# A change to a kernel

A Trainium2 kernel in raw Bass. Each change is traced through the code before it is run; then its result is given, and at the end why.

## The inputs

From the reference program:

~~~python
D_MODEL = 1024
BATCH = 1
SEQ = 256
DEPTH = 1
DEC_BATCH = 8
DEC_SEQ = 4
PAST_LEN = 2048
PAGE_SIZE = 128
LRU_WIDTH = D_MODEL
LRU_HEADS = 16
LRU_HEAD_DIM = LRU_WIDTH // LRU_HEADS
CONV_WIDTH = 4
LRU_C = 8.0
POOL_WIDTH = D_MODEL
POOL_WINDOWS = (2, 4, 8, 16)
POOL_GROUPS = len(POOL_WINDOWS)
POOL_GROUP_DIM = POOL_WIDTH // POOL_GROUPS
POOL_BUF = max(POOL_WINDOWS) - 1
N_EXPERTS = 32
TOP_K = 4
D_EXPERT = D_MODEL
SWIGLU_LIMIT = 7.0
SWIGLU_ALPHA = 1.702
PLE_DIM = 256
EPS = 1e-6
IN_COLS = LRU_WIDTH + POOL_WIDTH + 2 * D_MODEL
kernel_name = "hybrid_rglru_pool_moe_decode_step"
~~~

The reference program's inputs, by name, type and shape:

~~~text
x_prompt: float32 [1, 256, 1024]
x_sample: float32 [8, 4, 1024]
p_prompt: float32 [1, 1, 256, 256]
p_sample: float32 [1, 8, 4, 256]
state_lru_h: float32 [1, 8, 1024]
state_conv: float32 [1, 8, 3, 1024]
state_pool: float32 [1, 8, 15, 1024]
g_mix: float32 [1, 1024]
w_in: float32 [1, 1024, 4096]
conv_w: float32 [1, 4, 1024]
conv_b: float32 [1, 1024]
w_rg_a: float32 [1, 16, 64, 64]
b_rg_a: float32 [1, 1024]
w_rg_x: float32 [1, 16, 64, 64]
b_rg_x: float32 [1, 1024]
lru_lambda: float32 [1, 1024]
pool_w: float32 [1, 4, 256, 256]
pool_scale: float32 [1, 1024]
w_proj_a: float32 [1, 1024, 1024]
w_proj_b: float32 [1, 1024, 1024]
w_out: float32 [1, 1024, 1024]
g_moe: float32 [1, 1024]
w_router: float32 [1, 1024, 32]
b_router: float32 [1, 32]
w_gate_up: float32 [1, 32, 1024, 2048]
b_gate_up: float32 [1, 32, 2048]
w_down: float32 [1, 32, 1024, 1024]
b_down: float32 [1, 32, 1024]
g_ple: float32 [1, 1024]
w_ple_gate: float32 [1, 1024, 1024]
w_ple: float32 [1, 256, 1024]
g_ple_post: float32 [1, 1024]
g_final: float32 [1024]
~~~

## The kernel

This version passes the check below. Parts that the changes do not touch are left out, as marked.

~~~python
from contextlib import ExitStack
import concourse.bass as bass
from concourse import mybir
ALU = mybir.AluOpType
ACT = mybir.ActivationFunctionType
AX = mybir.AxisListType
F32 = mybir.dt.float32
BF16 = mybir.dt.bfloat16
I32 = mybir.dt.int32
U32 = mybir.dt.uint32
P = 128
D = 1024
KC = D // P
SEQ = 256
DB, DS = 8, 4
NTOK = SEQ + DB * DS
TT = 3
# ... lines 18 to 20 left out
PB = 15
# ... lines 22 to 26 left out
NE = 32
TOPK = 4
CAP = 64
PASSES = -(-NTOK // CAP)
NCH = NE * PASSES
LIMIT, ALPHA = 7.0, 1.702
XA_W = (CONV - 1) + SEQ + DB * (CONV - 1 + DS)
XC_W = XA_W - (CONV - 1)
XB_W = PB + SEQ + DB * (PB + DS)
SLOTS = 8
# ... lines 37 to 40 left out
CHUNK = {("gate", 0): (0, 3, 0), ("gate", 1): (0, 3, 1), ("hT", 1): (0, 3, 2),
         ("up", 0): (1, 3, 0), ("up", 1): (1, 3, 1), ("out", 1): (1, 3, 2),
# ... lines 43 to 49 stand in the diff
LAST = NE - 4
# ... lines 51 to 57 stand in the diff
QUARTERS, QW = 4, D // 4
GATE_LOADS, SMALL_LOADS = 4, 3
GU_PIECES, PIECES = KC // 2, KC // 2 + 2
QUAD_PIECES = 4 * PIECES
# ... lines 62 to 65 left out
V_GMIX, V_CW, V_CB, V_BRA, V_BRX, V_LAM, V_PS, V_GMOE, V_GPLE = 0, 8, 40, 48, 56, 64, 72, 80, 88
# ... lines 67 to 69 left out
def held_before(n):
    if n in AHEAD:
        return max((k for k in AHEAD if k < n and AHEAD[k] == AHEAD[n]), default=None)
    at = ring_turn(n) - SLOTS
    return next((k for k in range(n) if k not in AHEAD and ring_turn(k) == at), None)
def tail_place(n):
    return MOE_SLOT[(n - EXTRAS) % SLOTS]
def front_pieces():
    uses, turn = [0] * SLOTS, {}
    for w, j, s in FRONT:
        turn[(w, j)] = (s, uses[s])
# ... lines 81 to 91 left out
def plan_psum():
    turns, uses = {}, [0] * 8
    ring, at = [0, 1, 2, 7], [0]
    def take(name, bank=None):
# ... lines 96 to 98 left out
        turns[name] = (bank, uses[bank])
# ... lines 100 to 106 left out
    at[0] = 1
# ... lines 108 to 137 left out
        bank = 4 + (0 if last else i % 4)
        turns[name] = (bank, uses[bank] + 2 * LATE_QUAD * 2 + late_uses[2][bank] + (1 if last else 0))
# ... lines 140 to 147 left out
def chunk_turn(kind, m, s):
    bank, uses, first = CHUNK[kind, s]
# ... lines 150 to 154 left out
def hybrid_layer(nc, x_prompt, x_sample, p_prompt, p_sample, state_lru_h, state_conv, state_pool,
# ... lines 156 to 160 left out
    turns, bank_uses, late_uses = plan_psum()
    ctx = ExitStack()
    with ctx:
        def sb(name, shape, dt=F32):
            return ctx.enter_context(nc.sbuf_tensor(name, shape, dt))
        def sem(name):
            return ctx.enter_context(nc.semaphore(name))
        ps = ctx.enter_context(nc.psum_tensor("ps", [P, 8, 512], F32))
        ring = sb("ring", [P, SLOTS, KC, 512])
        x_tok = sb("x_tok", [P, TT, D])
# ... lines 171 to 174 left out
        before = sb("before", [P, P], BF16)
# ... lines 176 to 188 left out
        gain_pairs = sb("gain_pairs", [P, KC])
# ... lines 190 to 198 left out
        x_quarters = sb("x_quarters", [P, QW])
# ... lines 200 to 221 left out
        flat_x = x_tok[:].rearrange("p t d -> p (t d)")
# ... lines 223 to 229 left out
        flat_w = work[:].rearrange("p a b -> p (a b)")
# ... lines 231 to 233 left out
        W = KC * NTOK
        xg = flat_w[:, 0:2 * KC * CAP].rearrange("p (i c s) -> p c i s", i=2, c=KC)
        gate = flat_w[:, 1024:1536]
        up = flat_w[:, 1536:2048]
        sg = flat_w[:, 3 * W:3 * W + 512]
        hT = sg.rearrange("p (c s) -> p c s", s=CAP)
        ple = flat_w[:, W:W + 3 * D].rearrange("p (t d) -> p t d", t=TT)
        state_z = flat_w[:, W:W + 2 * D].rearrange("p (i d) -> p i d", i=2)
# ... lines 242 to 249 stand in the diff
        bias_parts = flat_w[:, W + 3 * D:W + 3 * D + 3 * D // 2].bitcast(BF16)
        o_pair = flat_w[:, 3 * W + 512:3 * W + 512 + D]
        hT_of = [o_pair[:, 0:512].rearrange("p (c s) -> p c s", s=CAP), hT]
        sel_w = flat_w[:, 3 * W + 1536:3 * W + 1920].rearrange("p (t s) -> p t s", t=TT)
        sel_wT = flat_w[:, 3 * W + 1920:3 * W + 2304].rearrange("p (t s) -> p t s", t=TT)
        free_rows = flat_w[:, 4 * W:4 * W + 2 * D]
        square_row = flat_w[:, 4 * W:4 * W + D]
# ... lines 257 to 260 left out
        sel = [flat_w[:, at:at + 2 * CAP] for at in (4 * W + 2 * D, 4 * W + 2 * D + 2 * CAP, 2 * D)]
# ... lines 262 to 271 left out
        landed = [sem(f"ring_landed{s}") for s in range(SLOTS)]
        filled = [sem(f"psum_filled{b}") for b in range(8)]
        emptied = [sem(f"psum_emptied{b}") for b in range(8)]
        x_landed = [sem(f"x_landed{t}") for t in range(TT)]
        extra_landed = [sem(f"extra_landed{x}") for x in range(EXTRAS)]
# ... lines 277 to 282 stand in the diff
        gates_landed = sem("gates_landed")
        small_landed = sem("small_landed")
# ... lines 285 to 317 left out
        t_landed = sem("tail_weights_landed")
        p_landed = sem("p_landed")
# ... lines 320 to 326 stand in the diff
        x1_copied = sem("x1_copied")
        sel_w_ready = sem("sel_w_ready")
# ... lines 329 to 355 left out
        def whole_piece(q):
            return ring[:, MOE_SLOT[q], :, :].rearrange("p a b -> p (a b)")
        def place(Q, i, q):
            at = STREAM.index((i, q))
            if isinstance(Q, int) and Q < OPENING:
                return ring_turn(Q * QUAD_PIECES + at) % SLOTS, ring_turn(Q * QUAD_PIECES + at) // SLOTS
            at -= EXTRAS
            return at % SLOTS, Q * (QUAD_PIECES // SLOTS) + at // SLOTS
        def extra_piece(Q, i, q):
            n = Q * QUAD_PIECES + STREAM.index((i, q)) if isinstance(Q, int) else None
            if n not in AHEAD:
                return None
            return AHEAD[n], sum(AHEAD[k] == AHEAD[n] for k in AHEAD if k < n)
        def wait_expert_piece(eng, Q, i, q):
# ... lines 370 to 379 stand in the diff
            return slice(32 * q, 32 * q + 32)
        def tile_columns(t, h):
            return slice(512 * h, 512 * h + 512) if t < TT - 1 else slice(0, QW)
        def wait_filled(eng, name):
            bank, turn = turns[name]
            eng.wait_ge(filled[bank], turn + 1)
            return bank
        def wait_read(eng, name):
            bank, turn = turns[name]
            eng.wait_ge(emptied[bank], turn + 1)
        def gathered_block(bank, c):
            return ps[:, bank, (c % 4) * P:(c % 4) * P + P].rearrange("p (i s) -> p i s", i=2)
        def begin_chunk(eng, kind, m, s):
            bank, turn = chunk_turn(kind, m, s)
            eng.wait_ge(emptied[bank], turn + bank_uses[bank])
            return bank
        def chunk_filled(eng, kind, m, s):
            bank, turn = chunk_turn(kind, m, s)
            eng.wait_ge(filled[bank], turn + (bank_uses[bank] + 1))
            return bank
        def chunk_read(eng, kind, m, s):
            bank, turn = chunk_turn(kind, m, s)
            eng.wait_ge(emptied[bank], turn + (bank_uses[bank] + 1))
        def pair_bank(t, h):
            return B_Y[2 * t + h] if t < TT - 1 else B_Y[-1]
        def sums_before(bank, m, late, final=False):
# ... lines 406 to 411 left out
        def wait_tail_filled(eng, name):
            bank, turn = tail_turns[name]
            eng.wait_ge(t_filled[bank], turn + 1)
            return bank
        def wait_tail_read(eng, name):
            bank, turn = tail_turns[name]
            eng.wait_ge(t_emptied[bank], turn + 1)
        class Chain:
            def __init__(self, eng, s):
                self.eng, self.s, self.n = eng, s, 0
            def __call__(self, ins):
                ins.then_inc(self.s, 1)
                self.n += 1
                return self.n
            def need(self, n):
                self.eng.wait_ge(self.s, n)
# ... lines 428 to 433 left out
        def load_vectors(eng, part):
            for at, v in shares[part]:
                rows = v.rearrange("a (c p) -> (a c) p", p=P) if v is not conv_w \
                    else v.rearrange("a k (c p) -> (a k c) p", p=P)
                eng.dma_start(raw_vec[at:at + rows.shape[0], :], rows).then_inc(vec_landed[part], 16)
        block = ctx.enter_context(nc.Block())
        @block.sync
        def _(sp):
            def piece(dst_slot, src):
                return sp.dma_start(ring[:, dst_slot, :, :], src.rearrange("(k p) c -> p k c", p=P))
            def front_piece_used(w, j):
                bank, turn = turns[last_product(w, j)]
                sp.wait_ge(filled[bank], turn + 1)
            for t in range(2):
                sp.dma_start(x_tok[:, t, :], x_prompt[0, P * t:P * t + P, :]).then_inc(x_landed[t], 16)
            sp.dma_start(x_tok[0:32, 2, :], x_sample.rearrange("b t d -> (b t) d")).then_inc(x_landed[2], 16)
# ... lines 450 to 455 left out
            for w, j, s in FRONT[1:]:
                if (w, j) == ("in", 1):
# ... lines 458 to 463 left out
                    sp.wait_ge(hist_landed, 16 * 3)
                    sp.dma_start(poolw[:], pool_w[0].rearrange("g (k p) c -> p g k c", p=P)).then_inc(small_landed, 16)
                    sp.dma_start(wrouter[:], w_router[0].rearrange("(k p) e -> p k e", p=P)).then_inc(small_landed, 16)
                    sp.dma_start(brouter[:], b_router[0:1, :].partition_broadcast(P)).then_inc(small_landed, 16)
# ... lines 468 to 473 left out
            def piece_used(i, q, quads):
                if q == GU_PIECES - 1 or q == PIECES - 1:
                    chunk_filled(sp, "up" if q < GU_PIECES else "out", quads * 2 + i // 2, i % 2)
                else:
                    sp.wait_ge(piece_used_up[q], quads * 4 + (i + 1))
            def ring_place_used(quads, at):
                later, holder = divmod(at + QUAD_PIECES - SLOTS, QUAD_PIECES)
                i, q = STREAM[holder]
                piece_used(4 * later + i, q, quads)
            def expert_piece(r, q, e):
# ... lines 484 to 488 left out
                sp.dma_start(whole_piece(r), src).then_inc(piece_landed[r], 16)
# ... lines 490 to 494 left out
            def piece_rows(n):
                quads, at = divmod(n, QUAD_PIECES)
                i, q = STREAM[at]
                e = 4 * quads + i
                if q < GU_PIECES:
                    return w_gate_up[0, e, 2 * P * q:2 * P * q + 2 * P, :].rearrange("(p k) c -> p (k c)", k=2)
                rows = 4 * P * (q - GU_PIECES)
                return w_down[0, e, rows:rows + 4 * P, :].rearrange("(p k) c -> p (k c)", k=4)
            def extra_rows(n, k, dst):
                sp.dma_start(dst, piece_rows(n)[:, D * k:D * k + dst.shape[1]]).then_inc(extra_landed[AHEAD[n]], 16)
            def extra_pieces():
                sp.wait_ge(bias_cast, BIAS_PARTS)
                sp.wait_ge(merged_ready, KC)
                extra_rows(SLOTS, 0, flat_u[:, 0:2 * D])
# ... lines 509 to 524 stand in the diff
                    extra_rows(n, 3, one)
                    return
                later, at = divmod(n, QUAD_PIECES)
                i, q = STREAM[at]
                expert_piece(ring_turn(n) % SLOTS, q, 4 * later + i)
            wait_filled(sp, ("gate", 3, 3))
            wait_filled(sp, ("pool", PG - 1, 1))
            sp.wait_ge(h_scanned, PG)
            sp.wait_ge(mult_ready, PG)
            wait_read(sp, ("z", 15))
# ... lines 535 to 547 left out
            sp.wait_ge(passes_ready, 1)
# ... lines 549 to 558 left out
            for t in range(2):
                sp.wait_ge(y_ready, t + 1)
                sp.dma_start(y_prompt[0, P * t:P * t + P, :], y_tok[:, t, :]).then_inc(y_stored, 16)
            sp.wait_ge(y_ready, TT)
            for q in range(QUARTERS):
                sp.dma_start(y_sample.rearrange("b t d -> (b t) d")[:, QW * q:QW * q + QW],
                             y_tok[own_quarter(q), 2, 0:QW]).then_inc(y_stored, 16)
            sp.wait_ge(y_stored, 16 * (2 + QUARTERS))
        @block.gpsimd
        def _(pool):
# ... lines 569 to 594 left out
            for t in range(2):
                pool.dma_start(x_tok[:, t, :], x_prompt[0, P * t:P * t + P, :]).then_inc(x_back, 16)
            for q in range(QUARTERS):
                pool.dma_start(x_quarters[own_quarter(q), :],
                               x_sample.rearrange("b t d -> (b t) d")[:, QW * q:QW * q + QW]).then_inc(x_back, 16)
# ... lines 600 to 634 left out
            pool.wait_ge(g_last_landed, 16 * (1 + QUARTERS))
# ... lines 636 to 639 left out
        def _(pe):
            def begin(name):
                bank, turn = turns[name]
                if turn:
                    pe.wait_ge(emptied[bank], turn)
                return bank
# ... lines 646 to 652 left out
            def wait_piece(w, j):
                s, turn = piece_turn[(w, j)]
# ... lines 655 to 701 left out
            def spread_factors():
# ... lines 703 to 708 left out
                mm.then_inc(filled[b], 1)
            def turn_histories():
                pe.wait_ge(hist_landed, 16 * 3)
                for i in range(3):
# ... lines 713 to 716 left out
                    mm.then_inc(filled[b], 1)
            seen = set()
            for n, c in enumerate(z_order()):
# ... lines 720 to 726 left out
                if n == HIST_BEHIND:
                    pe.wait_ge(vec_landed[1], 16 * len(shares[1]))
                    b = begin("vec1")
                    turn_block(b, 0, raw_vec[0:NVEC, :], NVEC).then_inc(filled[b], 1)
                    turn_histories()
                p, g = gates_behind(n), pool_behind(n)
                if p is not None:
# ... lines 734 to 736 left out
                    for i in range(2):
                        for q in range(2):
                            own = slice(64 * q, 64 * q + 64)
# ... lines 740 to 761 left out
            def turn_residual(t, h):
# ... lines 763 to 766 left out
                mm.then_inc(filled[b], 1)
            logits_bank = begin("logits")
            def router_logits(t):
# ... lines 770 to 777 left out
                mm.then_inc(filled[logits_bank] if t == TILES[-1] else logits_ready, 1)
            def out_block(half, t, ks, b):
# ... lines 780 to 782 left out
                if KC - 1 in ks:
                    mm.then_inc(filled[b], 1)
# ... lines 785 to 787 left out
            quarter_products(b, range(KC), out_rows[2],
                             lambda k, q: out_weights[q // 2][k][:, QW * (q % 2):QW * (q % 2) + QW], merged=True) \
                .then_inc(filled[b], 1)
            out_half(0, 0)
            turn_residual(2, 0)
            pe.wait_ge(fold_set, 1)
            pe.wait_ge(squares[1], 1)
            b = begin(("sum", 1))
            quarter_sums(1, b).then_inc(filled[b], 1)
# ... lines 797 to 818 left out
            ranks = begin("rank_ahead")
            for_quarters(ps[:, ranks, TT * NE:TT * NE + NE], expert_col[0:32, 0:32])
            tile_ranks(ranks, 2, [])
# ... lines 822 to 838 stand in the diff
            router_logits(1)
            gather_ahead(range(1, 4)).then_inc(filled[inputs_ahead], 1)
            pe.wait_ge(member_ready, 3)
            b = begin("rank")
            tile_ranks(b, 1, [2, 0])
            for t in range(TT):
                mm = pe.matmul(ps[:, b, TT * NE:TT * NE + NE], ones[:], member[:, t, :],
                               start=(t == 0), stop=(t == TT - 1))
            mm.then_inc(filled[b], 1)
            def turn_state(i, src):
                for h in range(2):
                    b = begin(("state", i, h))
                    for c in range(4):
                        mm = turn_block(b, c * P, src[:, 4 * h + c, :], P, DB + 1 if i == 2 else TAIL)
                    mm.then_inc(filled[b], 1)
            def turn_tails():
# ... lines 855 to 858 left out
                for t in range(TT):
# ... lines 860 to 862 left out
                    mm.then_inc(filled[b], 1)
            def embed():
# ... lines 865 to 871 left out
                mm.then_inc(filled[b], 1)
                for h in range(2):
                    b = begin(("spread", h))
                    pe.matmul(ps[:, b, :], iota_slot[0:1, 0:1].to_broadcast([1, P]),
                              g_post_row[:, 512 * h:512 * h + 512], start=True, stop=True).then_inc(filled[b], 1)
                for t, h in HALVES:
# ... lines 878 to 881 left out
                    else:
                        b = begin(("ple", t, h))
                        quarter_products(b, range(2), rows, lambda k, q: wple[:, k, QW * q:QW * q + QW]) \
                            .then_inc(filled[b], 1)
            def half(g):
                return slice(g * CAP, g * CAP + CAP)
            def gather(m, late):
# ... lines 889 to 904 stand in the diff
                for j, block in enumerate(h_blocks):
                    mm = pe.transpose(ps[:, b, j * P:j * P + P], block, ident[:])
                mm.then_inc(filled[b], 1)
            h_fours = up.rearrange("p (c k) -> p k c", k=4)
# ... lines 909 to 915 left out
            def gather_last_tile(c0):
                b = begin(("xg", c0))
# ... lines 918 to 935 stand in the diff
                        pe.wait_ge(emptied[b], inputs_gathered(b, m, late))
                    q = k // 2
                    if i % 2 == 1 and k == 2:
                        turn_hidden(m, 0)
                    if k % 2 == 0:
                        blocks = wait_expert_piece(pe, Q, i, q)
                    for kind, at in (("gate", 0), ("up", 1)):
                        b = CHUNK[kind, i % 2][0]
                        for g in range(2):
                            mm = pe.matmul(ps[half(g), b, :], xg[:, k, i % 2, :],
                                           blocks[2 * (k % 2) + at][:, 512 * g:512 * g + 512],
                                           start=False, stop=(k == KC - 1))
                        if k == KC - 1:
# ... lines 949 to 954 stand in the diff
                for k in range(4):
                    for g in range(2):
# ... lines 957 to 959 left out
                mm.then_inc(piece_used_up[GU_PIECES] if j == 0 else filled[b], 1)
            def add_pair(m, late, final=False):
# ... lines 962 to 964 left out
                for t, h in HALVES[-1:] + HALVES[:-1]:
# ... lines 966 to 973 left out
                    mm.then_inc(filled[bank], 1)
# ... lines 975 to 982 left out
            def turn_pair_weights(m):
# ... lines 984 to 987 left out
                mm.then_inc(filled[B_S], 1)
            def quad(Q, late, embeds=False, last=False):
                for j in range(2):
                    m, i = Q * 2 + j, 2 * j
                    first = isinstance(m, int) and m == 0
                    later = 2 if embeds and j == 1 else late
# ... lines 994 to 999 left out
                    if embeds and j == 1:
                        pe.wait_ge(squares[2], TT)
                        b = begin(("sum", 2))
                        quarter_sums(2, b).then_inc(filled[b], 1)
# ... lines 1004 to 1037 left out
            def begin_tail(name):
                bank, turn = tail_turns[name]
                if turn:
                    pe.wait_ge(t_emptied[bank], turn)
# ... lines 1042 to 1073 left out
        def _(act):
# ... lines 1075 to 1091 left out
            nc.scalar.copy(rstd_row, ps[:, b, 0:NTOK]).then_inc(emptied[b], 1)
            act.wait_ge(lam_abs, 1)
            nc.scalar.activation(lam[:, 2, :], lam[:, 1, :], ACT.Exp, scale=-1.0).then_inc(lam_exp, 1)
            def z_block(name, buf, pad, hist, tail_buf):
# ... lines 1096 to 1105 left out
                nc.scalar.copy(tail_buf, z[:, NTOK - TAIL:NTOK]).then_inc(emptied[b], 1)
# ... lines 1107 to 1114 left out
            def lru_gates(p):
                if p:
                    act.wait_ge(h_scanned, p)
                for kind, dst, bias in ((0, r_, V_BRA), (1, i_, V_BRX)):
                    for i in range(2):
                        c = 2 * p + i
                        for q in range(2):
                            b = wait_filled(act, ("gate", p, 2 * i + q))
                            own = slice(64 * q, 64 * q + 64)
                            src = own if kind == 0 else slice(64 - 64 * q, 128 - 64 * q)
                            ins = nc.scalar.activation(dst[own, i, :], ps[src, b, 0:XC_W], ACT.Sigmoid,
                                                       bias=vec[own, bias + c:bias + c + 1])
                            if kind == 0:
                                ins.then_inc(decay_gated, 1)
                            else:
                                ins.then_inc(emptied[b], 1)
# ... lines 1131 to 1185 left out
            for i in range(BIAS_PARTS):
# ... lines 1187 to 1189 left out
                nc.scalar.copy(bias_parts[0:rows, :], bias[0:rows, :]).then_inc(bias_cast, 1)
# ... lines 1191 to 1194 left out
            def keep_channels(t, h):
                b = wait_filled(act, ("xT", t, h))
                if t == TT - 1:
                    nc.scalar.copy(uT[:, :, tok(t)].rearrange("p (q j) s -> p q j s", j=2),
                                   ps[:, b, 0:2 * P].rearrange("p (j q s) -> p q j s", j=2, q=QUARTERS)) \
                        .then_inc(emptied[b], 1)
                    return
                dst = uT[:, :, tok(t)] if t != TILES[-1] else xT_last
                nc.scalar.copy(dst[:, 4 * h:4 * h + 4, :],
# ... lines 1204 to 1210 stand in the diff
                if at:
                    act.wait_ge(squares[1], at)
                tile_squares(1, t, x1[t], square_x1)
                if t < TT - 1:
                    root_of(t, at)
# ... lines 1216 to 1224 stand in the diff
                act.wait_ge(squares[1], 2 + h)
                nc.scalar.activation(square_x1[:, 512 * h:512 * h + 512], x_tok[:, 1, 512 * h:512 * h + 512],
# ... lines 1227 to 1229 left out
            half_squares(1)
            root_of(1, 2)
            for at, t in enumerate(TILES):
                if t == TILES[-1]:
                    act.wait_ge(gain_landed, 16)
                    b = wait_filled(act, ("xg", "ahead"))
                    for c in range(4):
                        ins = nc.scalar.activation(xg[:, c, :, :], gathered_block(b, c), ACT.Identity,
                                                   scale=gain_pairs[:, c:c + 1])
                    ins.then_inc(emptied[b], 1)
                act.wait_ge(top_ready, at + 1)
                nc.scalar.activation(wts[0:ROWS[t], t, 0:TOPK], top[0:ROWS[t], t, 0:TOPK], ACT.Exp,
                                     bias=wts[0:ROWS[t], t, 6:7],
                                     accum_out=wts[0:ROWS[t], t, 4:5]).then_inc(wts_raw, 1)
            def embedded(t, h):
                b = wait_filled(act, ("ple", t, h))
                own = tile_columns(t, h)
                nc.scalar.copy(ple[:, t, own], ps[:, b, 0:own.stop - own.start]).then_inc(emptied[b], 1)
            def keep_hidden(m, s):
                b = chunk_filled(act, "hT", m, s)
                nc.scalar.copy(hT_of[s].rearrange("p (g j) s -> p g j s", g=2),
                               ps[:, b, :].rearrange("p (j g s) -> p g j s", j=4, g=2)).then_inc(emptied[b], 1)
            def keep_tails():
                for h in range(2):
                    wait_filled(act, ("state", 2, h))
                for i in (2, 0, 1):
                    for h in range(2):
# ... lines 1257 to 1259 left out
                        nc.scalar.copy(dst, ps[0:DB + 1 if i == 2 else TAIL, b, :]).then_inc(emptied[b], 1)
# ... lines 1261 to 1265 left out
            def keep_embedding():
                wait_filled(act, ("spread", 1))
                for h in (2, 0, 1):
                    b = wait_filled(act, ("spread", h))
                    if h == 2:
                        nc.scalar.copy(g_post_q, ps[:, b, 0:QW]).then_inc(emptied[b], 1)
                    else:
                        nc.scalar.copy(g_post[:, 512 * h:512 * h + 512], ps[:, b, :]).then_inc(emptied[b], 1)
# ... lines 1274 to 1276 left out
            def copy_residual():
                act.wait_ge(squares[1], TT + 1)
                for t in range(2):
                    nc.scalar.copy(x2[t], x1[t]).then_inc(x1_copied, 1)
# ... lines 1281 to 1294 left out
            def keep_output(m, s, share=False):
                b = chunk_filled(act, "out", m, s)
                rows = o_pair[CAP * s:CAP * s + CAP, :]
                if share:
                    nc.scalar.copy(rows[:, 0:512], ps[0:CAP, b, :]).then_inc(o_half, 1)
                    return
                nc.scalar.copy(rows[:, 0:512], ps[0:CAP, b, :])
                nc.scalar.copy(rows[:, 512:1024], ps[CAP:2 * CAP, b, :]).then_inc(emptied[b], 1)
            def quad(Q, begins=False, embeds=False, ends=False):
                for j in range(2):
# ... lines 1305 to 1316 left out
                    act.wait_ge(filled[B_S], m * 2 + (bank_uses[B_S] + 1))
# ... lines 1318 to 1365 left out
        def _(dve):
# ... lines 1367 to 1432 left out
            def conv(p):
# ... lines 1434 to 1438 left out
                for k in range(CONV):
                    for i in range(2):
# ... lines 1441 to 1443 left out
                        if k == 0:
                            ins = V.tensor_scalar(xc[:, i, :], src, w, vec[:, V_CB + c:V_CB + c + 1],
                                                  ALU.mult, ALU.add)
                        else:
                            step.need(before_[i])
                            ins = V.scalar_tensor_tensor(out=xc[:, i, :], in0=src, scalar=w, in1=xc[:, i, :],
                                                         op0=ALU.mult, op1=ALU.add)
                        if k == CONV - 1 and i == 1:
                            ins.then_inc(xc_ready, 1)
                        else:
                            before_[i] = step(ins)
            def pooling(g):
# ... lines 1456 to 1472 left out
                for i in range(2):
                    own = [prompt_samples(t[:, i, :], PB)[1][:, :, PB:] for t in (src, xb)]
# ... lines 1475 to 1504 left out
            V.tensor_tensor(wrouter[:], wrouter[:], vec[:, V_GMOE:V_GMOE + KC].unsqueeze(2).to_broadcast([P, KC, NE]),
# ... lines 1506 to 1509 left out
            step.link(V.tensor_tensor(fold[:, 0:32], fold[:, 0:32], ident[:, 96:128], ALU.add))
# ... lines 1511 to 1517 stand in the diff
                b = wait_filled(dve, ("b", c))
# ... lines 1519 to 1532 left out
            dve.wait_ge(x_back, 16 * (2 + QUARTERS))
# ... lines 1534 to 1552 left out
            def add_out(half, t):
                b = wait_filled(dve, ("out", half, t))
                own = tile_columns(t, half)
                x_half = x1[t][:, own]
                V.tensor_tensor(x_half, x_half, ps[:, b, 0:own.stop - own.start], ALU.add).then_inc(emptied[b], 1)
# ... lines 1558 to 1567 left out
            def choose(t, at):
                R = ROWS[t]
# ... lines 1570 to 1574 left out
                ins = V.scalar_tensor_tensor(out=logits[0:R, t, :], in0=ps[0:R, b, t * NE:t * NE + NE],
                                             scalar=stat[0:R, 1, 3, t:t + 1], in1=brouter[0:R, :],
                                             op0=ALU.mult, op1=ALU.add)
                if at == TT - 1:
                    ins.then_inc(emptied[b], 1)
# ... lines 1580 to 1623 left out
            slots_of("rank_ahead", slice(0, TT, 2)).then_inc(emptied[turns["rank_ahead"][0]], 1)
# ... lines 1625 to 1635 left out
            dve.wait_ge(member_ready, TT)
            step.link(slots_of("rank", slice(1, 2)))
            select_tile(1, 0).then_inc(sel_ready, 1)
            b = turns["rank"][0]
            dve.wait_ge(gain_landed, 16)
            wait_read(dve, ("xg", "ahead"))
            for c0 in (0, 2):
                inputs = wait_filled(dve, ("xg", c0))
                for c in (c0, c0 + 1):
                    ins = V.scalar_tensor_tensor(out=xg[:, c, :, :], in0=gathered_block(inputs, c),
                                                 scalar=gain_pairs[:, c:c + 1], in1=xg[:, c, :, :],
                                                 op0=ALU.mult, op1=ALU.add)
                ins.then_inc(emptied[inputs], 1)
            dve.wait_ge(wts_raw, TT)
            step.link(V.reciprocal(wts[:, :, 5:6], wts[:, :, 4:5]))
            step.link(V.tensor_tensor(wts[:, :, 0:TOPK], wts[:, :, 0:TOPK], wts[:, :, 5:6].to_broadcast([P, TT, TOPK]),
# ... lines 1652 to 1654 left out
            V.tensor_reduce(comb[:], weighted.rearrange("p t k e -> p t e k"), AX.X, ALU.add).then_inc(comb_ready, 1)
            dve.wait_ge(comb_ready, 1)
# ... lines 1657 to 1660 left out
            for c in range(PASSES - 1, 0, -1):
                at = LAST + NE * (c - 1)
                first = NE - LAST if c == 1 else 0
# ... lines 1664 to 1673 stand in the diff
            V.tensor_copy(passes_i[0:1, 0:2], passes_f[0:1, 1:3]).then_inc(passes_ready, 1)
            def gathered(m, late):
                for j, b in enumerate(B_X):
                    dve.wait_ge(filled[b], inputs_gathered(b, m, late))
                    own = slice(2 * j, 2 * j + 2)
                    gains = gain_pairs[:, own].unsqueeze(2).unsqueeze(3).to_broadcast([P, 2, 2, CAP])
                    V.tensor_tensor(xg[:, own, :, :], ps[:, b, 0:2 * P].rearrange("p (c i s) -> p c i s", c=2, i=2), gains,
                                    ALU.mult).then_inc(emptied[b], 1)
            def add_pair(m, late, final=False):
                for t, h in HALVES[-1:] + HALVES[:-1]:
                    bank = pair_bank(t, h)
                    dve.wait_ge(filled[bank], sums_before(bank, m, late, final) + 1)
                    own = tile_columns(t, h)
# ... lines 1687 to 1689 left out
            def scale_embedding():
# ... lines 1691 to 1694 left out
                for t in range(TT):
                    n, gains = (D, g_post) if t < TT - 1 else (QW, g_post_q)
                    step(V.scalar_tensor_tensor(out=ple[:, t, 0:n], in0=ple[:, t, 0:n], scalar=stat[:, 2, 3, t:t + 1],
                                                in1=gains, op0=ALU.mult, op1=ALU.mult))
# ... lines 1699 to 1708 stand in the diff
                    .then_inc(hidden_ready, 1)
            def quad(Q, e0, late, embeds=False, ends=False):
                for j in range(2):
                    m, n, e = Q * 2 + j, Q * 4 + 2 * j, e0 + 2 * j
                    first, final = isinstance(m, int) and m == 0, ends and j == 1
                    if not first:
                        chunk_filled(dve, "out", m - 1, 1)
# ... lines 1716 to 1722 left out
                    for q in range(2):
                        for t in range(TT):
                            last = V.tensor_scalar(sel_w[:, t, CAP * q:CAP * q + CAP], iota_slot[:],
# ... lines 1726 to 1729 left out
                    if not final:
                        pick_expert(pick_gu[:, 0, :], e + 2).then_inc(pick_gu_ready, 1)
# ... lines 1732 to 1738 stand in the diff
                            mean(2, P, slice(0, 2))
                        add_pair(m, 2 if embeds and j == 1 else late)
# ... lines 1741 to 1761 left out
            V.tensor_copy(o_pair[CAP:2 * CAP, 512:1024], ps[CAP:2 * CAP, b, :]).then_inc(emptied[b], 1)
# ... lines 1763 to 1772 left out
            dve.wait_ge(g_last_landed, 16 * (1 + QUARTERS))
            for t in range(TT):
                n, gains = (D, g_last) if t < TT - 1 else (QW, g_last_q)
                for h in range(2 if t < TT - 1 else 1):
                    wait_tail_read(dve, ("pg", t, h))
                    own = tile_columns(t, h)
# ... lines 1779 to 1781 left out
                    ins = V.tensor_tensor(x_half, x_half, s, ALU.add)
                    if t < TT - 1 and h == 0:
                        step(ins)
                ins.then_inc(x3_ready, 1)
# ... lines 1786 to 1810 left out
~~~

## The check

Each version is built for the chip and then run in the instruction-level simulator with its race detector on. The run must end, and the outputs must be finite and agree with the reference within bounds. A version can fail by a data race, a semaphore race, a deadlock, NaN or inf, wrong values, a read of memory that it has not written, or a refusal by the build. The simulator fills memory that was never written with NaN and refuses most reads of bytes that still belong to an earlier tile.

## Change 1, to the kernel above

~~~diff
--- before.py
+++ after.py
@@ -43,7 +43,7 @@
          ("hT", 0): (2, 2, 0), ("out", 0): (2, 2, 1)}
 B_S, B_Y = 3, [4, 5, 6, 7, 3]
 B_X = [4, 5, 6, 7]
-FIRST_INPUTS = [(("xg", "ahead"), 6), (("xg", 0), 7), (("xg", 2), 6), (("xg", 4), 7)]
+FIRST_INPUTS = [(("xg", "ahead"), 6), (("xg", 0), 7), (("xg", 2), 6), (("xg", 4), 7), (("xg", 6), 4)]
 PAIRS = NE // 2
 QUADS = NE // 4
 LATE_QUAD = 4
@@ -51,7 +51,8 @@
 OPENING = 2
 AHEAD = {8: 0, 9: 1, 18: 1, 27: 1, 36: 1}
 EXTRAS = len(AHEAD)
-FIRST_LOADS = 3
+FIRST_LOADS = [3, 2]
+HALVED = 3
 TILES = [2, 0, 1]
 RAW_BLOCKS, HIST_BEHIND = 2, 2
 HALVES = [(0, 0), (0, 1), (1, 0), (1, 1), (2, 0)]
@@ -242,8 +243,9 @@
         state_h = flat_w[64:64 + DB + 1, W:W + D]
         p_sample_tok = flat_w[0:32, 2 * W:2 * W + PLE]
         p_tok = [p_prompt_tok[:, 0, :], p_prompt_tok[:, 1, :], p_sample_tok]
-        onehot = flat_w[:, 2 * W:2 * W + 384].rearrange("p (t k e) -> p t k e", t=TT, k=TOPK)
-        weighted = flat_w[:, 2 * W + 384:2 * W + 768].rearrange("p (t k e) -> p t k e", t=TT, k=TOPK)
+        sample_rows = flat_x[:, 2 * D:2 * D + QW].rearrange("p (c k) -> p k c", k=2)
+        onehot = flat_x[:, 2 * D + QW:2 * D + QW + 384].rearrange("p (t k e) -> p t k e", t=TT, k=TOPK)
+        weighted = flat_x[:, 2 * D + QW + 384:3 * D].rearrange("p (t k e) -> p t k e", t=TT, k=TOPK)
         below = sb("below", [P, PASSES])
         iota_slot = sb("iota_slot", [P, CAP])
         half_sums = stat[:, 4, 3, 0:2]
@@ -277,6 +279,8 @@
         h_kept = sem("h_kept")
         comb_ready = sem("comb_ready")
         piece_landed = [sem(f"piece_landed{i}") for i in range(SLOTS)]
+        half_used_up = sem("first_halves_used_up")
+        half_landed = [sem(f"half_piece_landed{x}") for x in range(HALVED)]
         piece_used_up = [sem(f"piece_used_up{q}") for q in range(PIECES)]
         vec_landed = [sem(f"vec_landed{i}") for i in range(2)]
         hist_landed = sem("hist_landed")
@@ -320,7 +324,6 @@
         g_last_landed = sem("g_last_landed")
         g_post_landed = sem("g_post_landed")
         gain_landed = sem("gain_landed")
-        x_cleared = sem("x_cleared")
         row_copied = sem("row_copied")
         fold_set = sem("fold_set")
         o_half = sem("o_half")
@@ -370,10 +373,12 @@
             extra = extra_piece(Q, i, q)
             if extra is not None:
                 x, turn = extra
-                eng.wait_ge(extra_landed[x], 16 * (FIRST_LOADS + 2 * turn))
+                eng.wait_ge(extra_landed[x], 16 * (FIRST_LOADS[x] + 2 * turn))
                 return extra_blocks[x]
             s, turn = place(Q, i, q)
             eng.wait_ge(piece_landed[s], turn * 16 + 16)
+            if isinstance(Q, int) and turn == 1 and s < HALVED:
+                eng.wait_ge(half_landed[s], 16)
             rows = whole_piece(s)
             return [rows[:, D * k:D * k + D] for k in range(4)]
         def own_quarter(q):
@@ -509,16 +514,23 @@
                 extra_rows(SLOTS, 3, free_rows[:, 0:D])
                 extra_rows(SLOTS + 1, 3, free_rows[:, D:2 * D])
                 sp.wait_ge(h_kept, 1)
-                extra_rows(SLOTS + 1, 0, flat_w[:, W:W + 2 * D])
+                extra_rows(SLOTS + 1, 0, flat_w[:, W:W + 3 * D])
             def extra_rest():
                 sp.wait_ge(squares[1], TT + 1)
                 extra_rows(SLOTS, 2, flat_u[:, 2 * D:3 * D])
-                sp.wait_ge(comb_ready, 1)
-                extra_rows(SLOTS + 1, 2, flat_w[:, W + 2 * D:W + 3 * D])
             def opening_piece(n):
-                later, at = divmod(held_before(n), QUAD_PIECES)
+                held = held_before(n)
+                if held < HALVED:
+                    sp.wait_ge(half_used_up, held + 1)
+                    sp.dma_start(whole_piece(held)[:, 0:2 * D], piece_rows(n)[:, 0:2 * D]) \
+                        .then_inc(half_landed[held], 16)
+                later, at = divmod(held, QUAD_PIECES)
                 i, q = STREAM[at]
                 piece_used(i, q, later)
+                if held < HALVED:
+                    sp.dma_start(whole_piece(held)[:, 2 * D:4 * D], piece_rows(n)[:, 2 * D:4 * D]) \
+                        .then_inc(piece_landed[held], 16)
+                    return
                 if n in AHEAD:
                     three, one = extra_parts[AHEAD[n]]
                     extra_rows(n, 0, three)
@@ -822,17 +834,32 @@
             tile_ranks(ranks, 0, [2]).then_inc(filled[ranks], 1)
             out_block(1, 1, range(5, KC), b)
             turn_residual(1, 0)
-            x_blocks = [x_tok[:, t, :].rearrange("p (j c k) -> p j k c", c=P, k=2) for t in range(TT)]
+            x_blocks = [x_tok[:, t, :].rearrange("p (j c k) -> p j k c", c=P, k=2) for t in range(TT - 1)]
             def gather_block(b, c, t, start, stop):
-                return pe.matmul(ps[:, b, (c % 4) * P:(c % 4) * P + P], x_blocks[t][:, c // 2, c % 2, :], sel[t],
-                                 start=start, stop=stop)
+                out = ps[:, b, (c % 4) * P:(c % 4) * P + P]
+                if t == TT - 1:
+                    own = own_quarter(c // 2)
+                    return pe.matmul(out, sample_rows[own, c % 2, :], sel[t][own, :], start=start, stop=stop)
+                return pe.matmul(out, x_blocks[t][:, c // 2, c % 2, :], sel[t], start=start, stop=stop)
+            def gather_samples(quarters):
+                for k in range(2):
+                    for q, b in quarters:
+                        own = own_quarter(q)
+                        pe.matmul(ps[:, b, k * P:k * P + P], sample_rows[own, k, :], sel[TT - 1][own, :],
+                                  start=(k == 0), stop=False)
+            def gather_prompt(q, b):
+                for k in range(2):
+                    for t in range(TT - 1):
+                        mm = pe.matmul(ps[:, b, k * P:k * P + P], x_blocks[t][:, q, k, :], sel[t],
+                                       start=False, stop=(k == 1 and t == TT - 2))
+                mm.then_inc(filled[b], 1)
             def gather_ahead(channels):
                 for c in channels:
                     for t in TILES[:2]:
                         mm = gather_block(inputs_ahead, c, t, t == TILES[0], t == TILES[1])
                 return mm
             pe.wait_ge(sel_ahead, 1)
-            pe.wait_ge(row_copied, QUARTERS)
+            pe.wait_ge(row_copied, 1)
             inputs_ahead = begin(("xg", "ahead"))
             gather_ahead(range(1))
             turn_residual(1, 1)
@@ -889,16 +916,9 @@
                 pe.wait_ge(sel_ready, m + 1)
                 for b in B_X:
                     pe.wait_ge(emptied[b], inputs_gathered(b, m, late) - 1)
-                for k in range(2):
-                    for q, b in enumerate(B_X):
-                        pe.matmul(ps[:, b, k * P:k * P + P], x_blocks[TT - 1][own_quarter(q), q, k, :],
-                                  sel[TT - 1][own_quarter(q), :], start=(k == 0), stop=False)
+                gather_samples(list(enumerate(B_X)))
                 for q, b in enumerate(B_X):
-                    for k in range(2):
-                        for t in range(TT - 1):
-                            mm = pe.matmul(ps[:, b, k * P:k * P + P], x_blocks[t][:, q, k, :], sel[t],
-                                           start=False, stop=(k == 1 and t == TT - 2))
-                    mm.then_inc(filled[b], 1)
+                    gather_prompt(q, b)
             def turn_hidden(m, s):
                 pe.wait_ge(hidden_ready, m * 2 + (s + 1))
                 b = begin_chunk(pe, "hT", m, s)
@@ -918,18 +938,19 @@
                 for c in range(c0, c0 + 2):
                     mm = gather_block(b, c, TILES[-1], True, True)
                 mm.then_inc(filled[b], 1)
-            def gather_rest():
-                b = begin(("xg", 4))
-                for c in range(4, KC):
-                    for t in TILES:
-                        mm = gather_block(b, c, t, t == TILES[0], t == TILES[-1])
-                mm.then_inc(filled[b], 1)
+            rest_banks = [turns[("xg", c)][0] for c in (4, 6)]
+            def gather_rest(c):
+                if c == 4:
+                    for c0 in (4, 6):
+                        begin(("xg", c0))
+                    gather_samples([(2, rest_banks[0]), (3, rest_banks[1])])
+                gather_prompt(c // 2, rest_banks[c // 2 - 2])
             def weigh_gate_up(Q, i, m, late):
                 first = isinstance(m, int) and m == 0
                 for k in range(KC):
-                    if first and i == 0 and k == 2:
-                        gather_rest()
-                    if first and i == 0 and k in (0, 2, 4):
+                    if first and i == 0 and k in (2, 4):
+                        gather_rest(k + 2)
+                    if first and i == 0 and k % 2 == 0:
                         wait_read(pe, ("xg", k))
                     elif i % 2 == 0 and k % 2 == 0 and not first:
                         b = B_X[k // 2]
@@ -949,6 +970,8 @@
                             mm.then_inc(filled[b], 1)
                     if k % 2 == 1 and k < KC - 1:
                         mm.then_inc(piece_used_up[q], 1)
+                    if first and i == 0 and k % 2 == 0 and q < HALVED:
+                        mm.then_inc(half_used_up, 1)
             def weigh_down(Q, i, j):
                 b = CHUNK["out", i % 2][0]
                 blocks = wait_expert_piece(pe, Q, i, GU_PIECES + j)
@@ -1204,7 +1227,7 @@
                                ps[:, b, :].rearrange("p (c t) -> p c t", c=4)[:, :, 0:ROWS[t]]) \
                     .then_inc(emptied[b], 1)
             act.wait_ge(bias_cast, BIAS_PARTS)
-            act.wait_ge(x_cleared, 1)
+            act.wait_ge(fold_set, 1)
             for at, t in enumerate(TILES[:2]):
                 for half in range(2 if t < TT - 1 else 1):
                     wait_read(act, ("out", half, t))
@@ -1216,9 +1239,7 @@
                 for h in range(2 if t < TT - 1 else 1):
                     keep_channels(t, h)
                 if t == TT - 1:
-                    for q in range(QUARTERS):
-                        nc.scalar.copy(x_tok[own_quarter(q), 2, QW * q:QW * q + QW], x_quarters[own_quarter(q), :]) \
-                            .then_inc(row_copied, 1)
+                    nc.scalar.copy(x_tok[:, TT - 1, 0:QW], x_quarters[:]).then_inc(row_copied, 1)
                     root_of(t, at)
             def half_squares(h):
                 wait_read(act, ("out", h, 1))
@@ -1511,7 +1532,6 @@
             for q in range(1, QUARTERS):
                 last = V.tensor_copy(fold[:, own_quarter(q)], fold[:, 0:32])
             last.then_inc(fold_set, 1)
-            V.memset(x_tok[:, TT - 1, :], 0.0).then_inc(x_cleared, 1)
             dve.wait_ge(ya_ready, PG)
             V.tensor_copy(h_tail[:], ya[:, :, SEQ - 1::DS]).then_inc(h_kept, 1)
             for c in range(KC):
@@ -1664,10 +1684,12 @@
                 step.link(V.tensor_scalar(slot[:, :, at + first:at + NE], slot[:, :, first:NE], float(-CAP * c), None,
                                           ALU.add))
             step.link(V.tensor_scalar(slot[:, :, LAST:NE], slot[:, :, 0:NE - LAST], float(-CAP), None, ALU.add))
-            inputs = wait_filled(dve, ("xg", 4))
-            V.tensor_tensor(xg[:, 4:8, :, :], ps[:, inputs, :].rearrange("p (c i s) -> p c i s", c=4, i=2),
-                            gain_pairs[:, 4:8].unsqueeze(2).unsqueeze(3).to_broadcast([P, 4, 2, CAP]), ALU.mult) \
-                .then_inc(emptied[inputs], 1)
+            for c in (4, 6):
+                inputs = wait_filled(dve, ("xg", c))
+                V.tensor_tensor(xg[:, c:c + 2, :, :],
+                                ps[:, inputs, 0:2 * P].rearrange("p (c i s) -> p c i s", c=2, i=2),
+                                gain_pairs[:, c:c + 2].unsqueeze(2).unsqueeze(3).to_broadcast([P, 2, 2, CAP]),
+                                ALU.mult).then_inc(emptied[inputs], 1)
             step.link(V.tensor_scalar(below[0:1, :], iota_pass[0:1, :], passes_f[0:1, 0:1], None, ALU.is_lt))
             step.link(V.tensor_reduce(passes_f[0:1, 1:2], below[0:1, :], AX.X, ALU.add))
             step.link(V.tensor_reduce(passes_f[0:1, 2:3], below[0:1, 1:PASSES], AX.X, ALU.add))
@@ -1699,10 +1721,10 @@
             def swiglu(m, s):
                 b = chunk_filled(dve, "gate", m, s)
                 V.tensor_scalar(gate, ps[:, b, :], LIMIT, None, ALU.min).then_inc(emptied[b], 1)
+                b = chunk_filled(dve, "up", m, s)
+                V.tensor_scalar(up, ps[:, b, :], LIMIT, -LIMIT, ALU.min, ALU.max).then_inc(emptied[b], 1)
                 dve.wait_ge(sig_ready, m * 2 + (s + 1))
                 V.tensor_tensor(gate, gate, sg, ALU.mult).then_inc(swish_ready, 1)
-                b = chunk_filled(dve, "up", m, s)
-                V.tensor_scalar(up, ps[:, b, :], LIMIT, -LIMIT, ALU.min, ALU.max).then_inc(emptied[b], 1)
                 dve.wait_ge(swish_ready, m * 2 + (s + 1))
                 chunk_read(dve, "up", m, s)
                 V.scalar_tensor_tensor(out=up, in0=up, scalar=1.0, in1=gate, op0=ALU.add, op1=ALU.mult) \
@@ -1732,7 +1754,7 @@
                     if not first:
                         if isinstance(m, int) and m == 1:
                             dve.wait_ge(x1_copied, 2)
-                            dve.wait_ge(row_copied, QUARTERS)
+                            dve.wait_ge(row_copied, 1)
                         if embeds and j == 1:
                             b = wait_filled(dve, ("sum", 2))
                             quarter_mean(2, b).then_inc(emptied[b], 1)
~~~

### Trace

1. Hunks in order.
- FIRST_INPUTS gains `("xg", 6)` in PSUM bank 4.
- `FIRST_LOADS` becomes `[3, 2]`; `HALVED = 3` is new.
- `onehot`/`weighted` move from `flat_w` to `flat_x`; `sample_rows` is new.
- Semaphores `half_used_up` and `half_landed[3]` arrive; `x_cleared` goes.
- `wait_expert_piece` takes per-extra counts and waits on half loads.
- SP: extra 9 loads 3D at once, the `comb_ready` wait goes, opening pieces split in two.
- PE: the gather is rewritten over `sample_rows`; `gather_rest` splits across two banks; `half_used_up` increments appear.
- ACT: waits `fold_set`, then makes one row copy in place of four.
- DVE: memset gone; xg 4..7 read in two parts; `swiglu` reordered; `row_copied` waited at 1.

2. Extra loads. Piece 8 has loads at k=0 (2D), 3 and 2: three, so 16*3 on `extra_landed[0]`. Piece 9 has `free_rows[:, D:2 * D]` and `flat_w[:, W:W + 3 * D]`: two, so 32. Pieces 18, 27, 36 add `three` and `one`, two each: 16*(2+2*turn) gives 64, 96, 128. The counts agree.

3. Is the newly early target free? W = 8*288 = 2304; the added block is 4352..5376. The old `onehot`/`weighted` were 4608..5376, and they move. `bias_parts` begins at 5376, just outside. `p_sample_tok` (4608..4864) and `ple` overlap, but pieces 18, 27 and 36 go through the same extra's `three`/`one` in the opening quads, so the embedding data must follow that extra's last use; its load lines are left out. The older layer data in 2W..3W has its owner left out; `sp.wait_ge(merged_ready, KC)` and `sp.wait_ge(h_kept, 1)` both precede the load. No printed reader remains exposed.

4. New `onehot`: 2D+QW = 2304..2688, `weighted` 2688..3072. Each needs 3*4*32 = 384 columns; the end is exactly 3D. Does it hit data still read? This is x_tok tile 2, columns 256..1023. The former full-width memset on DVE overwrote these same bytes, right after `fold_set`, so the initial sample rows were dead then; the DVE stores of `choose` and later come further down the same engine. All gathers of tile 2 now read columns 0..255 only. Closed.

5. ACT's copy `x_tok[:, TT - 1, 0:QW]` from `x_quarters`: 128 x 256 on both sides. Without the memset, is overwriting the initial rows ordered? ACT waits `fold_set` at 1, an increment that precedes the old memset, and also `("xT", 2, h)` filled by PE, whose matmuls complete in program order per the Trainium skill's TensorE page. All 128 partitions get written, so no stale value is gathered. One increment meets waits of 1 on PE and DVE.

6. Sample operands. `"p (c k) -> p k c"` with k=2: row 32q+s, column 2c+k is channel 256q+2c+k. The prompt view `"p (j c k) -> p j k c"` gives 256j+2c+k. They match with q = c//2, k = c%2. lhsT is [32,128] at partition 32q, and `sel[t][own, :]` starts at the same partition: legal row tiles, including 96. Previously the zero blocks cancelled the other quarters; a 32-row contraction now gives the same sum.

7. PSUM row tiles. Could two row tiles write one bank together? The skill's PSUM page warns of that collision. In `gather_ahead`, bank 6 gets c=0: tile 0 then a full K=128 matmul, c=1: tile 0 then full, c=2: tile 1 then full. A full matmul uses all four row groups, so tile 0's and tile 1's writes are never neighbours. In `gather_rest`, `gather_samples` puts quarter 2 in bank 7 and quarter 3 in bank 4, two banks. Each bank sees a single row tile before the full matmuls.

8. Accumulation flags. `start=(k == 0)` clears the bank; k=1 with start False overwrites cleared columns; `gather_prompt` accumulates in both halves. For the ahead bank, start at each c clears bits of earlier columns, but those groups have already taken t=0. The last tile goes to a separate bank. Correct values.

9. `gather_rest` schedule. At k=0 PE waits xg 0. At k=2 `begin` waits bank 7 (read of xg 0) and bank 4's former reader; samples for both, then prompt for quarter 2, increment bank 7; then wait xg 2. At k=4: prompt for quarter 3, increment bank 4, then wait xg 4. At k=6: wait xg 6. DVE reads xg 4, then waits xg 6. PE fills xg 6 before it waits on xg 4's read, so no cycle. The bank 4 turn comes from `plan_psum`, whose loop is left out; the late formula starts from `uses[bank]`, and `begin_chunk` from `bank_uses`, so an additional use is counted rather than hard-coded.

10. DVE reads `ps[:, inputs, 0:2 * P]`: 2*2*64 = 256, destination `xg[:, c:c + 2, :, :]`, gains [P,2,2,64]. One PSUM tensor input; shapes agree. Nothing else fills channels 4..7 first.

11. Halved pieces. Piece numbers 8 and 9 are in AHEAD, so 10, 11, 12 take ring turns 8, 9, 10 if `ring_turn` skips AHEAD, holding slots 0, 1, 2; `place` then gives turn 1, s 0..2, exactly the condition of the added wait. For quad 2 and beyond turn is at least 6. The first half is columns 0..2D, blocks 0 and 1. PE at even k reads `blocks[0]` and `blocks[1]`, and the following `mm.then_inc(half_used_up, 1)` is on the last of the four matmuls at k=0, 2, 4, values 1, 2, 3. SP waits held+1. Is the mm doubly incremented? The other increments are at odd k. Odd k still reads blocks 2 and 3 while the DMA writes 0 and 1: disjoint. The second half waits `piece_used` and raises `piece_landed` by 16 once, keeping 32. Each half has its own semaphore.

12. This needs STREAM's first three entries to be (0,0), (0,1), (0,2). STREAM is left out, but PE consumes expert 0's q=0,1,2 first, in that order. SP stalled on `half_used_up` 1 does not block PE: xg and pieces 0..3 need no piece at or after 10.

13. `swiglu`. `up` is now stored before the `sig_ready` wait. Could PE still be transposing the previous `h_fours = up...`? For s=1, `turn_hidden(m, 0)` is issued at i=1, k=2, before the k=7 matmul that fills "up". For s=0, `chunk_filled(dve, "out", m - 1, 1)` at the head of the pair comes after that expert's transposes. Both are ordered. ACT's sigmoid needs only gate, already released, so no cycle. `chunk_read("up")` and `swish_ready` still guard the final product.

14. Forecast: no fault follows from the printed lines. The riskiest new access is the early overwrite of half a ring slot, closed by `sp.wait_ge(half_used_up, held + 1)`; the remaining uncertainty is the unseen PSUM plan for bank 4 and the old owner of 4608..5376. The version is expected to pass.

Verdict before the run: it passes the check (chance of passing: 85 in 100).

### Result

The version failed with a data race.

~~~text
PsumBankConflict: PSUM bank conflict (core 0): PE WRITE(ps) and the earlier PE WRITE(ps) both use PSUM bank 6, partitions 0-31, and nothing orders them: the earlier instruction is PE instruction #597 and engine PE is only synchronized with PE instructions through #580. PSUM collision: two Tensor Engine matmuls from different row tiles (stationary operands at SBUF partitions 0 and 32, tiling mode 32x128) write the same PSUM bank quadrant (partitions 0-127 and 0-127) without ordering. The PE array runs different row tiles of one tiling mode concurrently; on trn2 this is NRT error 1004 (PSUM_COLLISION) at 4 or more fp32 columns per matmul and silently wrong sums at 1-2 columns.
Prior Instruction I-1675 :  PE Matmult out=[dt.float32@ps_set+3200:[[4096, 128], [1, 128]]] in=[dt.float32@work_set+2048:[[11520, 32], [1, 128]], dt.float32@x_tok_set+2049:[[3072, 32], [2, 128]]] start_tensor_calc=True stop_tensor_calc=False tile_size=(32, 128) tile_position=(0, 0) 
Current Instruction I-1677 :  PE Matmult out=[dt.float32@ps_set+3328:[[4096, 128], [1, 128]]] in=[dt.float32@work_set+370688:[[11520, 32], [1, 128]], dt.float32@x_tok_set+100352:[[3072, 32], [2, 128]]] start_tensor_calc=True stop_tensor_calc=False tile_size=(32, 128) tile_position=(32, 0) 
~~~

## Trying a fix

In bank 6 (`ps_set` columns from 3072), the earlier write at +3200 is channel block 1 and the current one at +3328 is block 2. Both are tile 2 products of `gather_ahead`. Because `own_quarter(c // 2)` now picks 32 rows, block 1 uses row tile (0, 0) and block 2 row tile (32, 0). The full-height matmul for tile 0 between them does not count as ordering for the check: PE is synchronized only through #580, short of #597. The change set this off with `sample_rows[own, c % 2, :]` in `gather_block`. Blocks 0 and 1 must be complete before block 2 starts. One completion wait there suffices, since blocks 2 and 3 share a row tile. `gather_samples` gives each bank one quarter, so it needs none.

~~~diff
--- before.py
+++ after.py
@@ -281,4 +281,5 @@
         piece_landed = [sem(f"piece_landed{i}") for i in range(SLOTS)]
         half_used_up = sem("first_halves_used_up")
+        quarter_gathered = sem("quarter_gathered")
         half_landed = [sem(f"half_piece_landed{x}") for x in range(HALVED)]
         piece_used_up = [sem(f"piece_used_up{q}") for q in range(PIECES)]
@@ -856,6 +857,10 @@
             def gather_ahead(channels):
                 for c in channels:
+                    if c == 2:
+                        pe.wait_ge(quarter_gathered, 1)
                     for t in TILES[:2]:
                         mm = gather_block(inputs_ahead, c, t, t == TILES[0], t == TILES[1])
+                    if c == 1:
+                        mm.then_inc(quarter_gathered, 1)
                 return mm
             pe.wait_ge(sel_ahead, 1)
~~~

The increment sits on block 1's last matmul, after both row tile 0 writes of bank 6, and PE waits for it before the first write of row tile 32. It is raised once and waited for at 1, behind work already issued, so it cannot deadlock. One semaphore is added to a total that is not fully printed. The larger risk is a hidden second fault: rows 32 to 127 of the moved `onehot` may be read unwritten now that the memset is gone. Chance of passing: 77 in 100.

The patched version passed the check.

The pass confirms that a completion wait between blocks 1 and 2 ends the conflict. Both row tiles still write bank 6, now in an enforced order, so the patch cures the fault; it was not run on a chip. It keeps every part of the change. The `onehot` risk was a guess at left-out lines, and no NaN appeared. No printed line shows another place to mend.

## Why change 1 failed

The deciding rule, in the message and the Trainium skill's PSUM page, is that software must synchronize different row tiles of one tiling mode that write one bank and 32-partition quadrant.

In the kernel before the change, `x_blocks` covered tile 2 over 128 zero-padded partitions, so `gather_block` used no row tiles; `gather` already did, with one bank per quarter.

What a chip would do is unclear. The skill measures real collisions between row tiles of one tiling mode; this kernel's order, with a full-array matmul between them, was not run on a chip.

The trace in hindsight. Step 7 went wrong. It listed bank 6 correctly (c = 1 on tile 0, c = 2 on tile 1), then closed on "A full matmul uses all four row groups, so tile 0's and tile 1's writes are never neighbours". It assumed that an intervening full matmul orders the two. The skill's PSUM page, which the step cited, leaves that synchronization to software. The step's last sentence, "Each bank sees a single row tile before the full matmuls", holds for the two banks that `gather_rest` gives `gather_samples` but not for bank 6 in `gather_ahead`, where row tile 32 writes after row tile 0.

`gather_samples` keeps quarters in separate banks; comparing it with `gather_ahead` would have shown the exception.

Step 11 also miscounts: for quad 2, `at -= EXTRAS` makes the first five places negative, so their turn is 6 - 1 = 5, not at least 6. The added `turn == 1` wait is still skipped there. Step 8's "The last tile goes to a separate bank" is false for c = 2, 3: `("xg", 2)` is bank 6 again, in a later turn that `begin` holds behind `emptied`, so the values still come out right. Step 14 ranked the half-slot overwrite riskiest, and its forecast of no fault rested on step 7.

To carry over. When a change narrows matmuls to partition slices that form different row tiles, list the writes to each PSUM bank and 32-partition quadrant by row tile, and require a wait or an explicit drain, or separate banks or quadrants, wherever two row tiles of one tiling mode meet. A full-height matmul issued between them did not count as ordering for this check.
